# A change to a kernel

A Trainium2 kernel in raw Bass. Each change is traced through the code before it is run; then its result is given, and at the end why.

## The inputs

From the reference program:

~~~python
D_MODEL = 1024
BATCH = 1
SEQ = 1024
DEPTH = 1
DEC_BATCH = 8
DEC_SEQ = 8
PAST_LEN = 1024
PAGE_SIZE = 128
MIX_W = D_MODEL
ATTN_W = MIX_W // 2
POOL_W = MIX_W - ATTN_W
HEAD_DIM = 64
N_HEADS = ATTN_W // HEAD_DIM
N_KV_HEADS = 2
HEADS_PER_KV = N_HEADS // N_KV_HEADS
SCALE = HEAD_DIM ** -0.5
ROT_DIM = HEAD_DIM // 4
ROPE_THETA = 500000.0
CMP_LEN = 32
CMP_STRIDE = 16
CMP_HID = HEAD_DIM
SEL_BLOCK = 64
SEL_TOPN = 16
WINDOW = 512
Q_BLOCK = 128
FORCE_BONUS = 1000.0
POOL_WINDOWS = (2, 4, 8, 16)
N_POOL_GROUPS = len(POOL_WINDOWS)
POOL_CH = POOL_W // N_POOL_GROUPS
POOL_HIST = max(POOL_WINDOWS) - 1
N_MEM = 256
MEM_HEADS = 4
MEM_HEAD_DIM = 128
MEM_W = MEM_HEADS * MEM_HEAD_DIM
D_FF = 4 * D_MODEL
EPS = 1e-6
KV_W = 2 * N_KV_HEADS * HEAD_DIM
IN_SPLITS = (ATTN_W, ATTN_W + KV_W, ATTN_W + 2 * KV_W, ATTN_W + 3 * KV_W, ATTN_W + 3 * KV_W + 3 * N_HEADS)
N_IN = ATTN_W + 3 * KV_W + 3 * N_HEADS + POOL_W
kernel_name = 'nsa_pool_hybrid_decode_step'
~~~

The reference program's inputs, by name, type and shape:

~~~text
x_prompt: float32 [1, 1024, 1024]
x_sample: float32 [8, 8, 1024]
cache_cmp_kv: float32 [1, 80, 128, 2, 2, 64]
cache_sel_kv: float32 [1, 80, 128, 2, 2, 64]
cache_win_kv: float32 [1, 8, 512, 2, 2, 64]
state_pool: float32 [1, 8, 15, 512]
cache_mem_kv: float32 [1, 8, 256, 2, 4, 128]
page_table: int32 [8, 8]
mem_prompt: float32 [1, 256, 1024]
w_in: float32 [1, 1024, 1816]
pe_cmp: float32 [1, 2, 32, 64]
w_cmp1: float32 [1, 2, 2048, 64]
w_cmp2: float32 [1, 2, 64, 64]
w_pool: float32 [1, 4, 128, 128]
g_attn_out: float32 [1, 512]
pool_scale: float32 [1, 512]
w_out: float32 [1, 1024, 1024]
g_norm1: float32 [1, 1024]
g_norm2: float32 [1, 1024]
g_mem: float32 [1, 1024]
w_mq: float32 [1, 1024, 512]
w_mkv: float32 [1, 1024, 1024]
w_mo: float32 [1, 512, 1024]
g_norm3: float32 [1, 1024]
w_up: float32 [1, 1024, 4096]
w_down: float32 [1, 4096, 1024]
g_final: float32 [1024]
~~~

## The kernel

This version passes the check below. Parts that the changes do not touch are left out, as marked.

~~~python
from contextlib import ExitStack
import numpy as np
import concourse.bass as bass
from concourse import mybir
F32 = mybir.dt.float32
F32R = mybir.dt.float32r
I32 = mybir.dt.int32
ALU = mybir.AluOpType
ACT = mybir.ActivationFunctionType
AX = mybir.AxisListType
P = 128
DM = 1024
SEQ = 1024
# ... lines 14 to 17 left out
NH, NG, HPG, HD = 8, 2, 4, 64
KVW = 2 * NG * HD
C_Q, C_KC, C_KS, C_KW, C_GL, C_PI, C_END = 0, 512, 768, 1024, 1280, 1304, 1816
# ... lines 21 to 25 left out
NCH = SEQ // STRIDE
NCMP = NCH - 1
SELB = 64
NMEM, MH, MD = 256, 4, 128
DFF = 4096
PW = 512
HIST = 15
EPS = 1e-6
NT = SEQ // P + 1
KC = DM // P
NEG = -1e30
TOK = SEQ + DB * DT
def rows_of(i):
    return P if i < NT - 1 else DB * DT
class Phase:
# ... lines 41 to 43 left out
    def sb(self, name, shape, dt=F32, side=None):
        return self.ctx.enter_context(self.nc.sbuf_tensor(f"{self.tag}_{name}", shape, dt, side=side))
    def ps(self, name, shape):
        return self.ctx.enter_context(self.nc.psum_tensor(f"{self.tag}_{name}", shape, F32))
    def sem(self, name):
        s = self.nc.alloc_semaphore(f"{self.tag}_{name}")
        self.sems.append(s)
        return s
# ... lines 52 to 57 left out
        self.eng, self.sem, self.n = eng, sem, 0
# ... lines 59 to 62 left out
def project(nc, tag, tiles, x_of, gain, weight, width, y, store, s_st, t, ident, rope=None, table=None, wait_stores=True):
# ... lines 64 to 66 left out
    RAW = 4
    with ExitStack() as ctx:
        ph = Phase(nc, ctx, tag)
# ... lines 70 to 97 left out
        s_th = ph.sem("xT_hi_made")
        s_tl = ph.sem("xT_lo_made")
# ... lines 100 to 108 left out
        with nc.Block() as block:
# ... lines 110 to 142 left out
            def _(act):
# ... lines 144 to 157 left out
                def hi(j):
                    r = rows_of(tiles[j])
                    for h in range(2):
# ... lines 161 to 163 left out
                        nc.scalar.copy(xT_hi[:, j % 2, 4 * h:4 * h + 4, 0:r], psT[h][:, :, 0:r]).then_inc(s_th, 1)
# ... lines 165 to 183 left out
            def _(dve):
                chain = Chain(dve, s_dve)
                def scale_x(j):
                    r = rows_of(tiles[j])
                    dve.wait_ge(s_sum, j + 1)
                    nc.vector.tensor_scalar(stat[0:r, 1, j:j + 1], stat[0:r, 0, j:j + 1], 1.0 / DM, EPS,
                                            ALU.mult, ALU.add).then_inc(s_ms, 1)
# ... lines 191 to 194 left out
                def rotate(chain, j, i, r):
                    q = y[0:r, i, C_Q:C_Q + AW].rearrange("p (h d) -> p h d", d=HD)
                    k = y[0:r, i, C_KS:C_KS + 2 * KVW].rearrange("p (b u g d) -> p b u g d", b=2, u=2, g=NG)[:, :, 0]
                    for part in range(2):
# ... lines 199 to 216 left out
                        last = nc.vector.tensor_tensor(o2, tt[2], tt[3], ALU.add)
                        if part == 0:
                            chain(last)
                        else:
                            last.then_inc(s_rope, 1)
                    if j + 1 < n:
                        chain.eng.wait_ge(s_rope, j + 1)
                def lo(j):
                    r = rows_of(tiles[j])
                    for h in range(2):
                        dve.wait_ge(s_th, 2 * j + h + 1)
                        nc.vector.tensor_tensor(xT_lo[:, j % 2, 4 * h:4 * h + 4, 0:r], psT[h][:, :, 0:r],
                                                xT_hi[:, j % 2, 4 * h:4 * h + 4, 0:r].bitcast(F32),
                                                ALU.subtract).then_inc(s_tl, 1)
# ... lines 231 to 235 left out
                for c in range(KC):
                    dve.wait_ge(s_hi, c + 1)
                    nc.vector.scalar_tensor_tensor(w_lo[:, c, :], w_raw[:, c % RAW, :], gT[:, c:c + 1],
                                                   w_hi[:, c, :].bitcast(F32), ALU.mult, ALU.subtract).then_inc(s_lo, 1)
# ... lines 240 to 255 left out
            def _(pe):
                if table is not None:
                    pe.wait_ge(s_id, 16)
                def transposes(j):
                    r = rows_of(tiles[j])
                    pe.wait_ge(s_xn, j + 1)
                    for c in range(KC):
                        if j and c % 4 == 0:
                            pe.wait_ge(s_tl, 2 * (j - 1) + c // 4 + 1)
# ... lines 265 to 269 left out
                for j, i in enumerate(tiles):
                    r = rows_of(i)
                    pe.wait_ge(s_tl, 2 * (j + 1))
# ... lines 273 to 292 left out
def pool_mix(nc, t, ident, yp, mT, w_raw, s_w):
# ... lines 294 to 296 left out
    with ExitStack() as ctx:
        ph = Phase(nc, ctx, "mix")
# ... lines 299 to 315 left out
        with nc.Block() as block:
# ... lines 317 to 343 left out
            def _(act):
                for k in range(NT + 1):
                    act.wait_ge(s_tr, k + 1)
                    if k < NT - 1:
                        dst, src = ext[:, :, HIST + k * P:HIST + (k + 1) * P], psT[k % 2][:, :, :]
                        nc.scalar.copy(dst, src).then_inc(s_ext, 1)
                        continue
                    n = DT if k == NT - 1 else HIST
                    for g in range(4):
                        dst = samples[:, g, :, HIST:seq_len] if k == NT - 1 else samples[:, g, :, 0:HIST]
# ... lines 354 to 360 left out
            def _(dve):
# ... lines 362 to 365 left out
                for g in range(4):
# ... lines 367 to 377 left out
                    nc.vector.scalar_tensor_tensor(diff[:, g, SEQ:TOK].rearrange("p (b s) -> p b s", b=DB), tail,
                                                   1.0 / wide, samples[:, g, :, HIST:seq_len], ALU.mult,
                                                   ALU.subtract).then_inc(s_d, 1)
                    dve.wait_ge(s_d, g + 1)
def compress(nc, t, ident, table, o, ck_s, cv_s, ck_hi, ck_lo, cv_p, s_stored, n_stored):
# ... lines 383 to 385 left out
    RAW = 3
    with ExitStack() as ctx:
        ph = Phase(nc, ctx, "cmp")
# ... lines 389 to 402 left out
        psP = ph.ps("psP", [P, 2, 2, HD])
# ... lines 404 to 424 left out
        with nc.Block() as block:
            def load_pages(eng, first, queue_sem):
                for q in range(DB):
                    if q >= RAW:
                        eng.wait_ge(s_pair, 4 * (q - RAW + 1))
                    for n in range(first, PAST // PAGE, 2):
                        page = eng.value_load(table[0:1, q * DB + n:q * DB + n + 1], min_val=0,
                                              max_val=cache.shape[0] - 1)
                        dst = raw[pairs * (n % 2):pairs * (n % 2) + pairs, q % RAW, n // 2].rearrange("p r c d -> p (r c d)")
# ... lines 434 to 491 left out
            def _(act):
# ... lines 493 to 508 left out
                for q in range(n_seq + 3):
# ... lines 510 to 519 left out
                        act.wait_ge(s_z, q - 1)
                        nc.scalar.activation(z3[:, :, q - 2], z[:, :, q - 2], ACT.Square).then_inc(s_sq, 1)
                    if 0 <= q - 3 < n_seq:
                        act.wait_ge(s_cu, q - 2)
                        nc.scalar.activation(z3[:, :, q - 3], z3[:, :, q - 3], ACT.Exp,
# ... lines 525 to 531 stand in the diff
            def _(dve):
                chain = Chain(dve, s_dve)
                nc.vector.memset(z[:, :, :, :, NCMP:NCH], 0.0)
                def pair(q):
                    n = DB // 2
# ... lines 537 to 545 left out
                for q in range(n_seq + 3):
# ... lines 547 to 552 left out
                    if 0 <= q - 1 < n_seq:
                        dve.wait_ge(s_late, q)
                        for c in range(2):
                            m = nc.vector.scalar_tensor_tensor(z[:, c, q - 1, :, 0:NCMP], psU[(q - 1) % 2][0:HD, c, :, 0:NCMP],
                                                               pe_b[:, c:c + 1], late[:, c, :, :], ALU.add, ALU.add)
                        m.then_inc(s_z, 1)
                    if 0 <= q - 2 < n_seq:
                        w = z3[:, :, q - 2]
                        dve.wait_ge(s_sq, q - 1)
                        chain(nc.vector.tensor_scalar(w, w, 0.044715, 1.0, ALU.mult, ALU.add))
                        nc.vector.tensor_tensor(w, w, z[:, :, q - 2], ALU.mult).then_inc(s_cu, 1)
                    if 0 <= q - 3 < n_seq:
                        w = z3[:, :, q - 3]
                        dve.wait_ge(s_ex, q - 2)
                        chain(nc.vector.tensor_scalar(w, w, 1.0, None, ALU.add))
                        chain(nc.vector.reciprocal(w, w))
# ... lines 569 to 577 stand in the diff
S_CMP0 = N_SEL + N_WIN
S_COLS = S_CMP0 + NCH
N_MID = PAST // SELB - 2
def sample_attention(nc, t, ident, table, o, yq, q_rot, ck_s, cv_s, aT):
    R = NH * DT
    KV = 3
    with ExitStack() as ctx:
        ph = Phase(nc, ctx, "smp")
# ... lines 586 to 590 left out
        q_pair = ph.sb("q_pair", [R, 2, HPG, NG, HD])
        q_bd = ph.sb("q_bd", [P, 2, DB, R])
        sel = ph.sb("sel", [P, KV, PAST // P, KVW])
        win = ph.sb("win", [P, KV, WIN // P, KVW])
        new = ph.sb("new", [DT, KV, 2, KVW])
# ... lines 596 to 600 left out
        pT = ph.sb("pT", [P, 2, 15, R])
# ... lines 602 to 605 left out
        psO = ph.ps("psO", [R, P])
# ... lines 607 to 630 left out
        s_pt = ph.sem("probs_transposed")
        s_pq = ph.sem("pT_copied")
        s_o = ph.sem("output_multiplied")
# ... lines 634 to 653 left out
        with nc.Block() as block:
            def load_pages(eng, first, b, queue_sem):
                if b >= KV:
                    eng.wait_ge(s_o, b - KV + 1)
# ... lines 658 to 670 left out
            def _(pool):
# ... lines 672 to 675 left out
                nc.gpsimd.tensor_copy(q_pair[:, 1, :, :, 0:ROT],
                                      q_rot[0:R, i_s].rearrange("p (g h) e -> p h g e", g=NG)).then_inc(s_qp, 1)
# ... lines 678 to 689 left out
            def _(pe):
# ... lines 691 to 729 left out
                def prob_transposes(b):
                    pe.wait_ge(s_p, b + 1)
                    for v in range(2):
# ... lines 733 to 735 left out
                        m.then_inc(s_pt, 1)
                def values(b):
# ... lines 738 to 744 left out
                    m.then_inc(s_o, 1)
# ... lines 746 to 764 left out
            def _(act):
# ... lines 766 to 768 left out
                nc.scalar.activation(gate_tok[:, :], yq[0:R, i_s, C_GL:C_PI], ACT.Exp, scale=-1.0).then_inc(s_ge, 1)
# ... lines 770 to 792 left out
                for b in range(DB):
# ... lines 794 to 800 left out
                    act.wait_ge(s_pt, 2 * b + 1)
                    if b >= 2:
                        act.wait_ge(s_o, b - 1)
                    nc.scalar.copy(pT[:, b % 2, 0:8, :], psT[0][:, :].rearrange("p (m r) -> p m r", r=R)).then_inc(s_pq, 1)
                    act.wait_ge(s_pt, 2 * b + 2)
                    nc.scalar.copy(pT[0:DT, b % 2, 8:10, :], psT[1][0:DT, 0:2 * R].rearrange("p (m r) -> p m r", r=R))
                    nc.scalar.copy(pT[:, b % 2, 10:14, :], psT[1][:, 2 * R:6 * R].rearrange("p (m r) -> p m r", r=R))
                    nc.scalar.copy(pT[0:HD, b % 2, 14, :], psT[1][0:HD, 6 * R:7 * R]).then_inc(s_pq, 1)
# ... lines 809 to 812 left out
                dst = aT[:, :, SEQ:TOK].rearrange("d m (b s) -> d b m s", b=DB)
                nc.scalar.copy(dst[0:HD], src[:, :, :, 0])
                nc.scalar.copy(dst[HD:P], src[:, :, :, 1]).then_inc(s_af, 1)
                act.wait_ge(s_af, 1)
            @block.vector
            def _(dve):
# ... lines 819 to 824 left out
                for v in range(2):
                    dve.wait_ge(s_qt, v + 1)
                    src = psT[v][:, 0:HPG * R].rearrange("p (h b s) -> p b h s", h=HPG, b=DB)
                    for g in range(NG):
                        dst = q_bd[g * HD:(g + 1) * HD, v, :, g * 32:(g + 1) * 32].rearrange("p b (h s) -> p b h s", h=HPG)
                        nc.vector.tensor_copy(dst, src[g * HD:(g + 1) * HD]).then_inc(s_qb, 1)
                dve.wait_ge(s_c, 48)
                def cmp_max(b):
                    st, S = stat[:, b % 2], sc[:, b % 2]
                    dve.wait_ge(s_s, b + 1)
                    if b >= 2:
                        dve.wait_ge(s_pt, 2 * (b - 1))
                    flat = psS[:, :, :].rearrange("p a b -> p (a b)")
                    nc.vector.tensor_tensor(S, flat[:, 0:S_COLS], mask[:, :], ALU.add).then_inc(s_sm, 1)
# ... lines 839 to 847 left out
                def selection(b):
# ... lines 849 to 855 left out
                    whole, halves, total, drop = (imp[:, b % 2, x] for x in range(4))
# ... lines 857 to 878 left out
                def keep_outputs(b):
                    dve.wait_ge(s_o, b + 1)
                    for g in range(NG):
                        nc.vector.tensor_copy(a_rows[g * 32:(g + 1) * 32, b, :],
                                              psO[g * 32:(g + 1) * 32, g * HD:(g + 1) * HD]).then_inc(s_a, 1)
# ... lines 884 to 898 left out
def prompt_attention(nc, t, ident, yq, q_rot, ck_hi, ck_lo, cv_p, aT):
    LAG = 2
    n_tiles = NT - 1
    units = [(i, g) for i in range(n_tiles) for g in range(NG)]
# ... lines 903 to 907 left out
    base = [0]
    for u in range(len(units)):
        base.append(base[-1] + len(key_blocks(u)))
    def steps():
# ... lines 912 to 934 left out
        yield "drain", (len(units) - 1, 0)
    def cols_of(i):
        return (i + 1) * P, (min(i, WB - 1) + 1) * P
    with ExitStack() as ctx:
        ph = Phase(nc, ctx, "att")
        identR = ph.sb("identR", [P, P], F32R)
        n_mask = 2 * P + n_tiles * NCH
        masksR = ph.sb("masksR", [P, n_mask], F32R)
        causal, oldest = masksR[:, 0:P], masksR[:, P:2 * P]
        gate = ph.sb("gate", [P, n_tiles, NH, 3])
        q_dup = ph.sb("q_dup", [P, 2, NH, 2, HD])
        k_dup = ph.sb("k_dup", [P, 2, NG, 2, HD])
# ... lines 947 to 962 stand in the diff
            a = (512 * (n % 2), 2) if (i + 1) * P <= 512 else (0, 1)
            nwin = cols_of(i)[1]
            b = (512 * (n % 2), 512 * (n % 2) + nwin, 2) if nwin + NCH <= 512 else (0, WB * P, 1)
            return *a, *b
        s_c = ph.sem("constants_loaded")
        s_mr = ph.sem("masks_rounded")
        s_ge = ph.sem("gate_exp")
        s_g = ph.sem("gate_made")
        s_qd = ph.sem("queries_doubled")
        s_kd = ph.sem("keys_doubled")
# ... lines 973 to 979 stand in the diff
        s_mb = ph.sem("win_cmp_max_made")
        s_ea = ph.sem("sel_exp_made")
        s_eb = ph.sem("win_cmp_exp_made")
        s_f = ph.sem("factors_made")
# ... lines 984 to 1002 stand in the diff
                sp.dma_start(prob[:, 0, 0:n_mask], t["k_pmask"]).then_inc(s_c, 16)
            @block.gpsimd
            def _(pool):
                def double_keys(i):
                    if i:
                        pool.wait_ge(s_qt, 5 * (i - 1) + 1)
                    k = yq[:, i, C_KS:C_KS + 2 * KVW].rearrange("p (b u g d) -> p b u g d", b=2, u=2, g=NG)[:, :, 0]
                    for b in range(2):
                        m = nc.gpsimd.tensor_copy(k_dup[:, b], k[:, b].unsqueeze(2).broadcast_to([P, NG, 2, HD]))
                    m.then_inc(s_kd, 1)
                def double_queries(i):
                    if i:
                        pool.wait_ge(s_qt, 5 * i)
                    q = yq[:, i, C_Q:C_Q + AW].rearrange("p (h d) -> p h d", d=HD).unsqueeze(2)
# ... lines 1017 to 1022 left out
                for kind, arg in steps():
                    if kind == "prep" and arg[1] == 1 and arg[0] + 1 < n_tiles:
                        double_keys(arg[0] + 1)
                    if kind == "prep" and arg[1] == 4 and arg[0] + 1 < n_tiles:
                        double_queries(arg[0] + 1)
                    if kind == "scale":
                        (u, hh), (i, g) = arg, units[arg[0]]
                        n = HPG * u + hh
                        slot = n % (2 * HPG)
                        pool.wait_ge(s_f, n + 1)
                        if hh < HPG - 1:
# ... lines 1034 to 1040 left out
            @block.tensor
            def _(pe):
                def product(u, arg):
                    i, g = units[u]
                    c0, branch, kb = key_blocks(u)[arg]
# ... lines 1046 to 1059 stand in the diff
                pe.wait_ge(s_mr, 2)
                fill = 0
                for kind, arg in steps():
                    if kind in ("block", "prep"):
                        if fill >= len(psT):
                            pe.wait_ge(*drained[fill - len(psT)])
                        fill += 1
                    if kind == "prep":
                        i, s = arg
                        pe.wait_ge(s_kd if s == 0 else s_qd, i + 1)
                        for x in range(4):
                            src = k_dup[:, x // 2, x % 2] if s == 0 else q_dup[:, (s - 1) % 2, 4 * ((s - 1) // 2) + x]
                            m = nc.tensor.transpose(bank[kind, arg][:, x, :], src.rearrange("p a b -> p (a b)"), ident[:, :])
                        m.then_inc(s_qt, 1)
                    elif kind == "sel scores":
                        (u, hh), (i, g) = arg, units[arg[0]]
                        n = HPG * u + hh
                        h = HPG * g + hh
                        nsel, _ = cols_of(i)
                        pe.wait_ge(s_ql, 5 * i + (3 if g == 0 else 5))
# ... lines 1080 to 1112 left out
                    elif kind == "block":
                        u, b = arg
                        n = base[u] + b
                        c0, branch, _ = key_blocks(u)[b]
                        w = NCH if branch == 2 else P
                        if b == 0:
                            pe.wait_ge(s_pv, u + 1)
                            pe.wait_ge(s_pp, HPG * (u + 1))
# ... lines 1121 to 1123 left out
                        m.then_inc(s_pt, 1)
                        if b >= LAG:
                            product(u, b - LAG)
                    elif kind == "drain":
                        n_b = len(key_blocks(arg[0]))
                        for b in range(max(0, n_b - LAG), n_b):
                            product(arg[0], b)
            @block.scalar
            def _(act):
# ... lines 1133 to 1136 left out
                nc.scalar.activation(gate[:, :, :, :].rearrange("p i h j -> p i (h j)"), yq[:, 0:n_tiles, C_GL:C_PI],
                                     ACT.Exp, scale=-1.0).then_inc(s_ge, 1)
                for kind, arg in steps():
                    if kind == "prep":
                        i, s = arg
                        p = prep_no(arg)
                        act.wait_ge(s_qt, p + 1)
# ... lines 1144 to 1151 stand in the diff
                    elif kind == "sel exp":
                        (u, hh), (i, g) = arg, units[arg[0]]
                        n = HPG * u + hh
                        slot = n % (2 * HPG)
                        nsel, _ = cols_of(i)
# ... lines 1157 to 1160 left out
                    elif kind == "win exp":
                        (u, hh), (i, g) = arg, units[arg[0]]
                        n = HPG * u + hh
                        slot = n % (2 * HPG)
# ... lines 1165 to 1167 left out
                        nc.scalar.activation(prob[:, slot, P_WIN0:P_WIN0 + nwin], flatB[:, b0:b0 + nwin], ACT.Exp,
                                             bias=stat[:, slot, 2:3], accum_out=stat[:, slot, 6:7])
                        nc.scalar.activation(prob[:, slot, P_CMP0:P_COLS], flatB[:, b1:b1 + NCH], ACT.Exp,
                                             bias=stat[:, slot, 0:1], accum_out=stat[:, slot, 4:5]).then_inc(s_eb, 1)
                    elif kind == "block":
# ... lines 1173 to 1188 stand in the diff
                flat_gate = gate[:, :, :, :].rearrange("p i h j -> p (i h j)")
                dve.wait_ge(s_ge, 1)
                chain(nc.vector.tensor_scalar(flat_gate, flat_gate, 1.0, None, ALU.add))
                nc.vector.reciprocal(flat_gate, flat_gate).then_inc(s_g, 1)
                dve.wait_ge(s_g, 1)
                for kind, arg in steps():
                    if kind == "prep":
                        i, s = arg
# ... lines 1197 to 1206 stand in the diff
                                                    ALU.subtract).then_inc(s_ql, 1)
                        else:
                            q = qS[HD:P, (s - 1) % 2, 4 * ((s - 1) // 2):4 * ((s - 1) // 2) + 4, :]
                            nc.vector.scalar_tensor_tensor(q, bank[kind, arg][HD:P, :, :], SCALE, q.bitcast(F32), ALU.mult,
                                                           ALU.subtract).then_inc(s_ql, 1)
                    elif kind == "sel max":
                        (u, hh), (i, g) = arg, units[arg[0]]
                        n = HPG * u + hh
                        st = stat[:, n % (2 * HPG), :]
# ... lines 1216 to 1219 left out
                    elif kind == "win max":
                        (u, hh), (i, g) = arg, units[arg[0]]
                        n = HPG * u + hh
                        st = stat[:, n % (2 * HPG), :]
# ... lines 1224 to 1232 left out
                    elif kind == "scale":
                        (u, hh), (i, g) = arg, units[arg[0]]
                        n = HPG * u + hh
                        slot = n % (2 * HPG)
# ... lines 1237 to 1241 left out
                        nc.vector.tensor_tensor(st[:, 12:15], st[:, 8:11], gate[:, i, HPG * g + hh, :], ALU.mult
                                                ).then_inc(s_f, 1)
                        dve.wait_ge(s_f, n + 1)
                        if hh == HPG - 1:
                            nc.vector.tensor_scalar(prob[:, slot, 0:cols_of(i)[0]], prob[:, slot, 0:cols_of(i)[0]],
                                                    st[:, 13:14], None, ALU.mult).then_inc(s_pv, 1)
                    elif kind == "block":
# ... lines 1249 to 1265 stand in the diff
            sp.wait_ge(s_hi, c - 1)
            sp.wait_ge(s_lo, c - 1)
        sp.dma_start(raw[:, c % 2, 0:src.shape[-1]], src).then_inc(s_w[c % 2], 16)
def mix_out(nc, t, x_of, aT, mT, x, raw, s_w):
    with ExitStack() as ctx:
        ph = Phase(nc, ctx, "out")
# ... lines 1272 to 1280 left out
        acc = [[ph.ps(f"acc{k}{h}", [P, 512]) for h in range(2)] for k in range(2)]
        psN = [ph.ps(f"psN{k}", [P, 2]) for k in range(2)]
# ... lines 1283 to 1299 left out
        with nc.Block() as block:
# ... lines 1301 to 1368 left out
            def _(dve):
# ... lines 1370 to 1378 left out
                def lo(j):
                    r = rows_of(j)
                    dve.wait_ge(s_mh, j + 1)
                    nc.vector.tensor_tensor(m_lo[:, j % 2, :, 0:r], mixg[:, :, 0:r], m_hi[:, j % 2, :, 0:r].bitcast(F32),
                                            ALU.subtract).then_inc(s_ml, 1)
# ... lines 1384 to 1386 left out
                for c in range(KC):
                    dve.wait_ge(s_hi, c + 1)
                    nc.vector.tensor_tensor(w_lo[:, c, :], raw[:, c, :], w_hi[:, c, :].bitcast(F32),
                                            ALU.subtract).then_inc(s_lo, 1)
                dve.wait_ge(s_x, 16 * NT)
                for j in range(NT):
# ... lines 1393 to 1397 left out
                    nc.vector.tensor_scalar(stat[0:r, j, 0:2], psN[j % 2][0:r, :], 1.0 / AW, EPS, ALU.mult,
                                            ALU.add).then_inc(s_ms, 1)
                    dve.wait_ge(s_sd, j + 1)
                    chain(nc.vector.reciprocal(stat[0:r, j, 4:6], stat[0:r, j, 2:4]))
                    for h in range(2):
# ... lines 1403 to 1406 left out
                        nc.vector.scalar_tensor_tensor(xh, acc[1][h][0:r, :], stat[0:r, j, 5:6], xh, ALU.mult,
                                                       ALU.add).then_inc(s_y, 1)
def cross_attention(nc, t, ident, o, x):
# ... lines 1410 to 1412 left out
    R = MH * DT
    MEM = 3
    with ExitStack() as ctx:
        ph = Phase(nc, ctx, "cross")
# ... lines 1417 to 1436 left out
        pT_hi = ph.sb("pT_hi", [P, n_kb, MH, P], F32R)
        pT_lo = ph.sb("pT_lo", [P, n_kb, MH, P], F32R)
# ... lines 1439 to 1449 left out
        psO = ph.ps("psO", [P, 4, P])
# ... lines 1451 to 1465 left out
        s_th = ph.sem("xT_hi_made")
        s_tl = ph.sem("xT_lo_made")
# ... lines 1468 to 1471 left out
        s_ql = ph.sem("q_lo_made")
# ... lines 1473 to 1476 left out
        s_pt = ph.sem("probs_transposed")
        s_ph = ph.sem("pT_hi_made")
        s_pl = ph.sem("pT_lo_made")
        s_o = ph.sem("outputs_made")
# ... lines 1481 to 1491 left out
        s_oc = ph.sem("sample_outputs_copied")
# ... lines 1493 to 1499 left out
        with nc.Block() as block:
            @block.sync
            def _(sp):
# ... lines 1503 to 1505 left out
                for m in range(1, DB + 1):
# ... lines 1507 to 1509 left out
                    elif m > MEM:
                        sp.wait_ge(s_o, n_prompt + m - MEM)
# ... lines 1512 to 1518 left out
            def _(pe):
# ... lines 1520 to 1526 left out
                def q_products(j):
                    r = rows_of(j)
                    pe.wait_ge(s_tl, 2 * (j + 1))
                    if j:
                        pe.wait_ge(s_ql, j)
# ... lines 1532 to 1544 left out
                def scores(j):
                    pe.wait_ge(s_ql, j + 1)
# ... lines 1547 to 1553 left out
                def prob_transposes(j):
                    pe.wait_ge(s_p, j + 1)
                    pe.wait_ge(s_tl, 2 * (j + 2))
                    for kb in range(n_kb):
                        for h in range(MH):
                            m = nc.tensor.transpose(psT[kb][:, h, :], prob[:, h, kb * P:(kb + 1) * P], ident[:, :])
                        m.then_inc(s_pt, 1)
                def values(j):
# ... lines 1562 to 1570 left out
                    m.then_inc(s_o, 1)
# ... lines 1572 to 1604 left out
                def sample_keys(b):
                    pe.wait_ge(s_mem[(b + 1) % MEM], 16 * ((b + 1) // MEM + 1))
                    for kb in range(n_kb):
                        if b:
                            pe.wait_ge(s_kc, n_kb * (b - 1) + kb + 1)
# ... lines 1610 to 1623 left out
                def sample_prob_transposes(b):
# ... lines 1625 to 1632 left out
                    m.then_inc(s_pt, 1)
                def sample_values(b):
# ... lines 1635 to 1643 left out
                    m.then_inc(s_o, 1)
# ... lines 1645 to 1666 left out
                pe.wait_ge(s_oc, 1)
# ... lines 1668 to 1673 left out
            def _(act):
# ... lines 1675 to 1682 left out
                def x_hi(j):
                    r = rows_of(j)
                    for h in range(2):
# ... lines 1686 to 1688 left out
                        nc.scalar.copy(xT_hi[:, 4 * h:4 * h + 4, 0:r], psT[h][:, :, 0:r]).then_inc(s_th, 1)
# ... lines 1690 to 1699 left out
                for kb in range(n_kb):
                    act.wait_ge(s_mt, kb + 1)
                    nc.scalar.copy(kT_hi[:, kb], psT[kb][:, :, :]).then_inc(s_mh, 1)
# ... lines 1703 to 1714 left out
                for j in range(n_prompt):
# ... lines 1716 to 1724 left out
                    for kb in range(n_kb):
                        act.wait_ge(s_pt, n_kb * j + kb + 1)
                        nc.scalar.copy(pT_hi[:, kb], psT[kb][:, :, :]).then_inc(s_ph, 1)
                    q_copy(j + 1)
                    act.wait_ge(s_o, j + 1)
                    if j:
                        act.wait_ge(s_y, 2 * j)
                    nc.scalar.copy(oT_hi[:, :, :], psO[:, :, :]).then_inc(s_oh, 1)
# ... lines 1733 to 1736 left out
                def keys_copy(b):
                    for kb in range(n_kb):
                        act.wait_ge(s_kt, n_kb * b + kb + 1)
                        nc.scalar.copy(kT_s[:, b % 2, kb], psT[kb][:, :, :]).then_inc(s_kc, 1)
# ... lines 1741 to 1747 left out
                for b in range(DB):
                    if b + 1 < DB:
                        sample_exp(b + 1)
                    act.wait_ge(s_pt, n_kb * n_prompt + b + 1)
# ... lines 1752 to 1756 left out
                nc.scalar.copy(qm[0:r, :], psQ[0:r, :]).then_inc(s_oc, 1)
                act.wait_ge(s_ot, 1)
                nc.scalar.copy(oT_hi[:, :, 0:r], psO[:, :, 0:r]).then_inc(s_oh, 1)
            @block.vector
            def _(dve):
# ... lines 1762 to 1794 left out
                nc.vector.tensor_tensor(v_lo[:, :, :], mem[:, 0, :, AW:2 * AW], v_hi[:, :, :].bitcast(F32),
                                        ALU.subtract).then_inc(s_mlo, 1)
                x_lo(0)
                norm(1)
                def weight_lo(c):
                    src, whi, wlo = weights[c]
                    dve.wait_ge(s_hi, c + 1)
                    nc.vector.tensor_tensor(wlo, raw[:, c % 2, 0:src.shape[-1]], whi.bitcast(F32),
                                            ALU.subtract).then_inc(s_lo, 1)
# ... lines 1804 to 1807 left out
                for j in range(n_prompt):
# ... lines 1809 to 1820 left out
                    for kb in range(n_kb):
                        dve.wait_ge(s_ph, n_kb * j + kb + 1)
                        nc.vector.tensor_tensor(pT_lo[:, kb], psT[kb][:, :, :], pT_hi[:, kb].bitcast(F32),
                                                ALU.subtract).then_inc(s_pl, 1)
# ... lines 1825 to 1827 left out
                    nc.vector.tensor_tensor(oT_lo[:, :, :], psO[:, :, :], oT_hi[:, :, :].bitcast(F32),
                                            ALU.subtract).then_inc(s_ol, 1)
# ... lines 1830 to 1852 left out
                def own_heads(b):
                    dve.wait_ge(s_o, n_prompt + b + 1)
# ... lines 1855 to 1866 left out
                nc.vector.tensor_tensor(oT_lo[:, :, 0:r], psO[:, :, 0:r], oT_hi[:, :, 0:r].bitcast(F32),
                                        ALU.subtract).then_inc(s_ol, 1)
                add_y(i_s)
def mlp(nc, t, ident, x, y_of, s_st):
# ... lines 1871 to 1873 left out
    with ExitStack() as ctx:
        ph = Phase(nc, ctx, "mlp")
# ... lines 1876 to 1906 left out
        s_th = ph.sem("xT_hi_made")
        s_tl = ph.sem("xT_lo_made")
# ... lines 1909 to 1926 left out
        def steps():
# ... lines 1928 to 1931 left out
            for g in range(len(groups)):
                todo = [("final", i) for i in groups[g - 1]] if g else []
                todo += list(tile_steps(g + 1)) if g + 1 < len(groups) else []
                last = g == len(groups) - 1
# ... lines 1936 to 1952 left out
        drained = {}
        n_x = n_up = 0
        for kind, arg, n in plan:
            if kind == "x":
                n_x += 1
                drained[n] = (s_tl, n_x)
            elif kind == "f":
                n_up += 1
                drained[n] = (s_re, n_up)
            elif kind == "loop":
                for m in range(arg[1], arg[2]):
                    n_up += 1
                    drained[n + m - arg[1]] = (s_re, n_up)
# ... lines 1966 to 1969 left out
        with nc.Block() as block:
# ... lines 1971 to 1998 left out
            def _(pe):
# ... lines 2000 to 2007 left out
                def down(g, i, u, first=False, end=False):
# ... lines 2009 to 2011 left out
                    for k, tile in enumerate(groups[g]):
                        r = rows_of(tile)
                        for half in range(2):
                            if first and g:
                                pe.wait_ge(s_acc, 6 * (g - 1) + 2 * k + half + 1)
                            for n_pass, (a, b) in enumerate(((h_hi, dn_hi), (h_hi, dn_lo), (h_lo, dn_hi))):
                                last = nc.tensor.matmul(acc[k][half][0:r, :], a[:, u % 2, at:at + r],
# ... lines 2019 to 2021 left out
                    last.then_inc(s_dn, 1)
                n_t = 0
                for kind, arg, n in plan:
                    if kind in ("x", "f") and n >= 2:
                        pe.wait_ge(*drained[n - 2])
# ... lines 2027 to 2035 left out
                    elif kind == "f":
                        g, i, u = arg
                        if i + u == g * n_f:
                            pe.wait_ge(s_tl, 6 * (g + 1))
# ... lines 2040 to 2052 left out
            def _(act):
# ... lines 2054 to 2091 left out
                for kind, arg, n in plan:
# ... lines 2093 to 2095 left out
                    elif kind == "x":
# ... lines 2097 to 2103 left out
                        nc.scalar.copy(xT_hi[:, g % 2, 4 * h:4 * h + 4, k * P:k * P + r], src).then_inc(s_th, 1)
# ... lines 2105 to 2117 left out
            def _(dve):
                chain = Chain(dve, s_dve)
                n_s = n_t = 0
                def rms(which, i):
# ... lines 2122 to 2124 left out
                    nc.vector.tensor_scalar(st[:, 1:2], st[:, 0:1], 1.0 / DM, EPS, ALU.mult, ALU.add).then_inc(s_ms, 1)
# ... lines 2126 to 2128 left out
                def up_part(i, u):
                    k, a = u % 4 // PF, u % PF
                    dve.wait_ge(s_uh, i + (u + 1))
                    nc.vector.tensor_tensor(up_lo[:, u % 2], up_raw[:, k, :, a * P:(a + 1) * P],
                                            up_hi[:, u % 2].bitcast(F32), ALU.subtract).then_inc(s_ul, 1)
                def down_part(i, u):
                    k, a = u % 4 // PF, u % PF
                    dve.wait_ge(s_dh, i + (u + 1))
                    nc.vector.tensor_tensor(dn_lo[:, u % 2], dn_raw[:, k, a, :], dn_hi[:, u % 2].bitcast(F32),
                                            ALU.subtract).then_inc(s_dl, 1)
                def hidden(g, i, u):
# ... lines 2140 to 2151 left out
                    nc.vector.tensor_tensor(h_lo[:, u % 2, 0:w], h_2[:, 0:w], h_hi[:, u % 2, 0:w].bitcast(F32),
                                            ALU.subtract).then_inc(s_hl, 1)
# ... lines 2154 to 2156 left out
                for kind, arg, n in plan:
# ... lines 2158 to 2166 left out
                    elif kind == "x":
                        g, i, h = arg
                        r = rows_of(i)
                        dve.wait_ge(s_th, n_t + 1)
# ... lines 2171 to 2173 left out
                        nc.vector.tensor_tensor(xT_lo[sl], src, xT_hi[sl].bitcast(F32), ALU.subtract).then_inc(s_tl, 1)
# ... lines 2175 to 2182 left out
                    elif kind == "end":
                        g = arg[0]
                        for k, i in enumerate(groups[g]):
                            r = rows_of(i)
                            for half in range(2):
# ... lines 2188 to 2190 left out
                                nc.vector.tensor_tensor(xh, acc[k][half][0:r, :], xh, ALU.add).then_inc(s_acc, 1)
# ... lines 2192 to 2236 left out
def build(nc, t, o):
    with ExitStack() as ctx:
# ... lines 2239 to 2259 left out
        aT = mixed.sb("aT", [P, 4, TOK], side="right")
        yq_scope = top.ctx.enter_context(ExitStack())
        ys = Phase(nc, yq_scope, "proj")
        yq = ys.sb("yq", [P, NT, C_PI])
        q_rot = ys.sb("q_rot", [P, NT, NH, ROT])
        with ExitStack() as c2:
            def store_kv(eng, sem, i):
# ... lines 2267 to 2272 left out
                for name, c in (("cmp", C_KC), ("sel", C_KS), ("win", C_KW)):
                    if i < NT - 1:
                        dst = o[f"p_{name}_kv"][0, 0].rearrange("n u g d -> n (u g d)")
# ... lines 2276 to 2278 left out
                        eng.dma_start(dst[at:at + P, :], yq[:, i, c:c + KVW]).then_inc(sem, 16)
                        n += 1
                    elif name != "win":
                        dst = o[f"s_{name}_kv"][0].rearrange("b n u g d -> (b n) (u g d)")
                        eng.dma_start(dst, yq[0:DB * DT, i, c:c + KVW]).then_inc(sem, 16)
                        n += 1
                    else:
                        dst = o["s_win_kv"][0].rearrange("b n u g d -> b n (u g d)")
                        for b in range(DB):
                            eng.dma_start(dst[b, WIN - DT:WIN, :], yq[b * DT:b * DT + DT, i, c:c + KVW]).then_inc(sem, 16)
                        n += DB
                return n
            cs = Phase(nc, c2, "rope").sb("cs", [P, NT, ROT])
            n_kv_stores = project(nc, "qkv", all_tiles, x_of, t["g_norm1"][0], t["w_in"][0][:, 0:C_PI], C_PI, yq, store_kv,
                    stored[2], t, ident, rope=(q_rot, cs),
                                  wait_stores=False)
        with ExitStack() as c3:
# ... lines 2296 to 2302 stand in the diff
                cv_s = ph.sb("cv_s", [HD, DB, P])
                compress(nc, t, ident, table, o, ck_s, cv_s, ck_hi, ck_lo, cv_p, stored[2], n_kv_stores)
                sample_attention(nc, t, ident, table, o, yq, q_rot, ck_s, cv_s, aT)
            prompt_attention(nc, t, ident, yq, q_rot, ck_hi, ck_lo, cv_p, aT)
# ... lines 2307 to 2348 left out
~~~

## The check

Each version is built for the chip and then run in the instruction-level simulator with its race detector on. The run must end, and the outputs must be finite and agree with the reference within bounds. A version can fail by a data race, a semaphore race, a deadlock, NaN or inf, wrong values, a read of memory that it has not written, or a refusal by the build. The simulator fills memory that was never written with NaN and refuses most reads of bytes that still belong to an earlier tile. The race detector takes semaphore waits and drains, with what follows from them, as order. Queue order serves between TensorE's matmuls and transposes, except in the row-tile case below; on another engine it does not order a compute instruction's write after an earlier compute instruction's read, whatever the distance. It also counts as data races, when nothing orders them, two engines on one PSUM bank and 32-partition quadrant, reads included; two matmuls from different row tiles of one tiling mode into one bank and quadrant; and two Pool instructions in which different Q7 cores both read or both write the same 16 partitions, the cores being counted from each operand's start partition. A wait on an engine's compute instruction covers its earlier compute instructions. Most reads of SBUF or PSUM bytes last written under another tensor's name are refused, padding included.

## Change 1, to the kernel above

~~~diff
--- before.py
+++ after.py
@@ -525,7 +525,7 @@
                                              scale=-2.0 * 0.7978845608028654).then_inc(s_ex, 1)
                 act.wait_ge(s_out, 1)
                 nc.scalar.copy(ck_hi[:, :, :], psP[:, 0, :, :])
-                nc.scalar.copy(cv_p[0:NCMP, :, 0:HD], psP[0:NCMP, 1, :, :])
+                nc.scalar.copy(cv_p[0:NCMP, :, :], psP[0:NCMP, 1, :, :])
                 nc.scalar.copy(cv_s[:, 0:4, :], psV[0][:, :, :])
                 nc.scalar.copy(cv_s[:, 4:8, :], psV[1][:, :, :]).then_inc(s_fin, 1)
             @block.vector
@@ -569,9 +569,7 @@
                         nc.vector.tensor_tensor(w, w, z[:, :, q - 3], ALU.mult).then_inc(s_ge, 1)
                 dve.wait_ge(s_fin, 1)
                 nc.vector.tensor_copy(ck_s[:, :, :], psT[0][:, :, :].rearrange("p a b -> p (a b)").rearrange("p (b n) -> p b n", b=DB))
-                nc.vector.tensor_tensor(ck_lo[:, :, :], psP[:, 0, :, :], ck_hi[:, :, :].bitcast(F32), ALU.subtract)
-                chain(nc.vector.tensor_tensor(cv_p[0:NCMP, :, HD:P], psP[0:NCMP, 1, :, :],
-                                              cv_p[0:NCMP, :, 0:HD].bitcast(F32), ALU.subtract))
+                chain(nc.vector.tensor_tensor(ck_lo[:, :, :], psP[:, 0, :, :], ck_hi[:, :, :].bitcast(F32), ALU.subtract))
 N_SEL = PAST + DT
 N_WIN = WIN + DT
 S_WIN0 = N_SEL
@@ -947,16 +945,13 @@
         qS = ph.sb("qS", [P, 2, NH, P], F32R)
         k_hi = ph.sb("k_hi", [P, 2, NG, SEQ], F32R)
         k_lo = ph.sb("k_lo", [P, 2, NG, SEQ], F32R)
-        v_st = ph.sb("v_st", [P, 2, n_tiles, NG, P], F32R)
         prob = ph.sb("prob", [P, 2 * HPG, P_COLS])
         stat = ph.sb("stat", [P, 2 * HPG, 16])
-        pT_hi = ph.sb("pT_hi", [P, LAG + 1, 4 * P], F32R)
-        pT_lo = ph.sb("pT_lo", [P, LAG + 1, 4 * P], F32R)
-        other = ph.sb("other", [P, 2, P])
+        pT = ph.sb("pT", [P, LAG + 1, 4 * P])
         psA = ph.ps("psA", [P, 2, 512])
         psB = ph.ps("psB", [P, 2, 512])
         psT = [ph.ps(f"psT{k}", [P, 4, P]) for k in range(3)]
-        psO = ph.ps("psO", [P, 4, P])
+        psO = ph.ps("psO", [HD, HPG, P])
         flatA = psA[:, :, :].rearrange("p a b -> p (a b)")
         flatB = psB[:, :, :].rearrange("p a b -> p (a b)")
         def places(i, n):
@@ -973,7 +968,6 @@
         s_qt = ph.sem("prep_transposed")
         s_qh = ph.sem("prep_hi_made")
         s_ql = ph.sem("prep_lo_made")
-        s_vh = ph.sem("value_hi_made")
         s_sa = ph.sem("sel_scores_made")
         s_sb = ph.sem("win_cmp_scores_made")
         s_ma = ph.sem("sel_max_made")
@@ -984,19 +978,21 @@
         s_pv = ph.sem("probs_scaled_by_vector")
         s_pp = ph.sem("probs_scaled_by_pool")
         s_pt = ph.sem("probs_transposed")
-        s_th = ph.sem("pT_hi_made")
-        s_tl = ph.sem("pT_lo_made")
+        s_ta = ph.sem("pT_copied_by_scalar")
+        s_tv = ph.sem("pT_copied_by_vector")
         s_o = ph.sem("unit_output_made")
-        s_oc = ph.sem("other_halves_copied")
-        s_od = ph.sem("output_drained")
+        s_oa = ph.sem("odd_heads_drained_by_scalar")
+        s_ov = ph.sem("even_heads_drained_by_vector")
         s_dve = ph.sem("vector_chain")
         def prep_no(arg):
             return 5 * arg[0] + arg[1]
+        def copied(n):
+            return (s_tv, n // 2 + 1) if n % 2 else (s_ta, n // 2 + 1)
         bank, drained = {}, []
         for kind, arg in steps():
             if kind in ("block", "prep"):
                 bank[kind, arg] = psT[len(drained) % len(psT)]
-                drained.append((s_tl, base[arg[0]] + arg[1] + 1) if kind == "block" else (s_ql, prep_no(arg) + 1))
+                drained.append(copied(base[arg[0]] + arg[1]) if kind == "block" else (s_ql, prep_no(arg) + 1))
         with nc.Block() as block:
             @block.sync
             def _(sp):
@@ -1046,14 +1042,14 @@
                     n = base[u] + arg
                     last = arg == len(key_blocks(u)) - 1
                     rows = NCMP if branch == 2 else P
-                    val = cv_p[0:NCMP, g, :] if branch == 2 else v_st[:, branch, kb, g, :]
-                    pe.wait_ge(s_th, n + 1)
+                    c_v = C_KS + branch * KVW + NG * HD + g * HD
+                    val = cv_p[0:NCMP, g, :] if branch == 2 else yq[:, kb, c_v:c_v + HD]
+                    pe.wait_ge(*copied(n))
                     if arg == 0 and u:
-                        pe.wait_ge(s_od, u)
+                        pe.wait_ge(s_oa, u)
+                        pe.wait_ge(s_ov, u)
                     out = psO[:, :, :].rearrange("p a b -> p (a b)")
-                    nc.tensor.matmul(out, val, pT_hi[0:rows, n % (LAG + 1), :], start=(arg == 0), stop=False)
-                    pe.wait_ge(s_tl, n + 1)
-                    m = nc.tensor.matmul(out, val, pT_lo[0:rows, n % (LAG + 1), :], start=False, stop=last)
+                    m = nc.tensor.matmul(out, val, pT[0:rows, n % (LAG + 1), :], start=(arg == 0), stop=last)
                     if last:
                         m.then_inc(s_o, 1)
                 pe.wait_ge(s_c, 16)
@@ -1144,8 +1140,6 @@
                         if s == 0:
                             dst = k_hi[:, :, :, i * P:(i + 1) * P]
                             nc.scalar.copy(dst, bank[kind, arg][:, :, :].rearrange("p (b g) t -> p b g t", b=2)).then_inc(s_qh, 1)
-                            v = yq[:, i, C_KS:C_KS + 2 * KVW].rearrange("p (b u g d) -> p b u g d", b=2, u=2, g=NG)[:, :, 1]
-                            nc.scalar.copy(v_st[:, :, i, :, 0:HD], v).then_inc(s_vh, 1)
                         else:
                             dst = qS[:, (s - 1) % 2, 4 * ((s - 1) // 2):4 * ((s - 1) // 2) + 4, :]
                             nc.scalar.mul(dst, bank[kind, arg][:, :, :], SCALE).then_inc(s_qh, 1)
@@ -1173,16 +1167,16 @@
                         u, b = arg
                         n = base[u] + b
                         w = NCH if key_blocks(u)[b][1] == 2 else P
-                        act.wait_ge(s_pt, n + 1)
-                        nc.scalar.copy(pT_hi[0:w, n % (LAG + 1), :], bank[kind, arg][0:w].rearrange("p a b -> p (a b)")).then_inc(s_th, 1)
+                        if n % 2 == 0:
+                            act.wait_ge(s_pt, n + 1)
+                            nc.scalar.copy(pT[0:w, n % (LAG + 1), :], bank[kind, arg][0:w].rearrange("p a b -> p (a b)")
+                                           ).then_inc(s_ta, 1)
                     elif kind == "drain":
                         u = arg[0]
+                        i, g = units[u]
                         act.wait_ge(s_o, u + 1)
-                        if u:
-                            act.wait_ge(s_od, u)
-                        halves = psO[:, :, :].rearrange("p (m e) t -> p e m t", e=2)
-                        nc.scalar.copy(other[0:HD], halves[HD:P, 0])
-                        nc.scalar.copy(other[HD:P], halves[0:HD, 1]).then_inc(s_oc, 1)
+                        nc.scalar.copy(aT[HD:P, 2 * g:2 * g + 2, i * P:(i + 1) * P],
+                                       psO[:, :, :].rearrange("p (m e) t -> p e m t", e=2)[:, 1]).then_inc(s_oa, 1)
             @block.vector
             def _(dve):
                 chain = Chain(dve, s_dve)
@@ -1197,10 +1191,6 @@
                         p = prep_no(arg)
                         dve.wait_ge(s_qh, p + 1)
                         if s == 0:
-                            dve.wait_ge(s_vh, i + 1)
-                            v = yq[:, i, C_KS:C_KS + 2 * KVW].rearrange("p (b u g d) -> p b u g d", b=2, u=2, g=NG)[:, :, 1]
-                            nc.vector.tensor_tensor(v_st[:, :, i, :, HD:P], v, v_st[:, :, i, :, 0:HD].bitcast(F32),
-                                                    ALU.subtract)
                             nc.vector.tensor_tensor(k_lo[:, :, :, i * P:(i + 1) * P],
                                                     bank[kind, arg][:, :, :].rearrange("p (b g) t -> p b g t", b=2),
                                                     k_hi[:, :, :, i * P:(i + 1) * P].bitcast(F32),
@@ -1249,17 +1239,16 @@
                         u, b = arg
                         n = base[u] + b
                         w = NCH if key_blocks(u)[b][1] == 2 else P
-                        dve.wait_ge(s_th, n + 1)
-                        nc.vector.tensor_tensor(pT_lo[0:w, n % (LAG + 1), :], bank[kind, arg][0:w].rearrange("p a b -> p (a b)"),
-                                                pT_hi[0:w, n % (LAG + 1), :].bitcast(F32), ALU.subtract).then_inc(s_tl, 1)
+                        if n % 2:
+                            dve.wait_ge(s_pt, n + 1)
+                            nc.vector.tensor_copy(pT[0:w, n % (LAG + 1), :], bank[kind, arg][0:w].rearrange("p a b -> p (a b)")
+                                                  ).then_inc(s_tv, 1)
                     elif kind == "drain":
                         u = arg[0]
                         i, g = units[u]
-                        dve.wait_ge(s_oc, u + 1)
-                        halves = psO[:, :, :].rearrange("p (m e) t -> p e m t", e=2)
-                        dst = aT[:, 2 * g:2 * g + 2, i * P:(i + 1) * P]
-                        nc.vector.tensor_tensor(dst[0:HD], halves[0:HD, 0], other[0:HD], ALU.add)
-                        nc.vector.tensor_tensor(dst[HD:P], halves[HD:P, 1], other[HD:P], ALU.add).then_inc(s_od, 1)
+                        dve.wait_ge(s_o, u + 1)
+                        nc.vector.tensor_copy(aT[0:HD, 2 * g:2 * g + 2, i * P:(i + 1) * P],
+                                              psO[:, :, :].rearrange("p (m e) t -> p e m t", e=2)[:, 0]).then_inc(s_ov, 1)
 def split_weight_loads(sp, raw, srcs, s_w, s_hi, s_lo):
     for c, src in enumerate(srcs):
         if c >= 2:
@@ -2296,7 +2285,7 @@
             ph = Phase(nc, c3, "ckv")
             ck_hi = ph.sb("ck_hi", [P, NG, NCH], F32R)
             ck_lo = ph.sb("ck_lo", [P, NG, NCH], F32R)
-            cv_p = ph.sb("cv_p", [HD, NG, P], F32R)
+            cv_p = ph.sb("cv_p", [HD, NG, HD])
             with ExitStack() as c4:
                 ph = Phase(nc, c4, "ckv_s")
                 ck_s = ph.sb("ck_s", [P, DB, NCH])
~~~

### Trace

1. The hunks, in order.
- Compress, ScalarE: the copy from `psP[0:NCMP, 1]` now fills all of `cv_p[0:NCMP, :, :]`.
- Compress, VectorE: the low half of `cv_p` goes; `chain` moves to the `ck_lo` subtraction.
- Buffers: `v_st`, `pT_hi`, `pT_lo`, `other` go; `pT` [128, 3, 512] fp32 comes; `psO` becomes [64, 4, 128].
- Semaphores: `s_vh`, `s_th`, `s_tl`, `s_oc`, `s_od` go; `s_ta`, `s_tv`, `s_oa`, `s_ov` and `copied(n)` come; `drained` uses `copied`.
- `product`: one fp32 matmul, values read straight from `yq` or `cv_p`, waits on `copied(n)`, `s_oa`, `s_ov`.
- ScalarE prep: the `v_st` copy goes.
- ScalarE block: copies even n into `pT`; drain copies odd heads from `psO` to `aT[HD:P]`.
- VectorE prep: the `s_vh` wait and the `v_st` subtraction go.
- VectorE block: copies odd n into `pT`; drain copies even heads from `psO` to `aT[0:HD]`.
- `build`: `cv_p` becomes [64, 2, 64] fp32.

2. `cv_p`. The destination `cv_p[0:63, :, :]` is [63, 2, 64] and the source `psP[0:63, 1]` is [63, 2, 64], so the shapes match. `product` reads `cv_p[0:NCMP, g, :]`, rows 0 to 62, all written by that copy. Row 63 is never read.

3. End of compress on VectorE. `dve.wait_ge(s_fin, 1)` still stands before both remaining instructions. `s_fin` rides on ScalarE's last copy and covers the earlier `ck_hi` and `cv_p` copies, so VectorE reads `psP` after ScalarE has left it. `chain` is still on the last VectorE instruction. The body of `Chain` is left out.

4. The index `c_v`. The old view was `yq[:, i, 768:1280]` as (b u g d) at u = 1, so the offset is 768 + 256b + 128 + 64g. The new `c_v = C_KS + branch * KVW + NG * HD + g * HD` gives 896 for branch 0, g 0; 960 for g 1; 1152 and 1216 for branch 1. The largest end is 1280, below `C_PI` = 1304. The offsets agree, and `project` wrote these bytes under the name `yq` in an earlier phase.

5. Matmul operands. The stationary `val` is [128, 64] or [63, 64] in SBUF, starting at partition 0. The moving `pT[0:rows, slot, :]` is [rows, 512] in SBUF, fp32 like `val`. The output is [64, 512] fp32: 512 × 4 = 2048 bytes, exactly one bank, within the one-bank rule that the Trainium skill gives in "PSUM — Partial Sum Buffer". `start=(arg == 0)` opens each unit's group, and no other group uses that bank. For the compressed block, `w` = 64 rows of `pT` are written and 63 are read. PSUM use stays 2 + 2 + 3 + 1 = 8 banks, and SBUF use shrinks.

6. The counts in `copied(n)`. ScalarE copies n = 0, 2, 4 and raises `s_ta` to 1, 2, 3; `copied(0)` = (`s_ta`, 1), `copied(4)` = (`s_ta`, 3). VectorE copies n = 1, 3, 5 and raises `s_tv` to 1, 2, 3; `copied(1)` = (`s_tv`, 1), `copied(5)` = (`s_tv`, 3). For any last n, n // 2 + 1 is the rank of that copy on its engine. Each semaphore has one incrementing engine, so each wait is met by one increment only.

7. Reuse of `psT` banks. PE waits on `drained[fill - 3]` before refilling a bank. For a block that is `copied(n)`, raised by the only reader of that bank. One engine now reads each block bank, where two did before. Prep banks keep `s_qh` then `s_ql`; VectorE's `dve.wait_ge(s_qh, p + 1)` stays, and `s_ql` still rides on the `k_lo` subtraction.

8. Reuse of `pT` slots. Does copy n overwrite slot n % 3 while product n − 3 still reads it? Block b issues its transposes, increments `s_pt`, then `product(u, b - 2)`. So product n − 3 is issued at block n − 1, before the transposes of block n. Take n = 3: product 0 follows the transposes of block 2, the transposes of block 3 follow, and VectorE waits `s_pt >= 4`. A wait on a TensorE instruction covers its earlier ones, so product 0 is done. Across units the last two products are issued at "drain"; their place relative to the next unit's blocks is set in `steps()`, whose body is left out. The wait value `s_pt, n + 1` is unchanged for even n, and odd n gets the same form.

9. PE rewriting `psO`. At `arg == 0` of unit u ≥ 1, PE waits `s_oa >= u` and `s_ov >= u`. Each is incremented once per drain, on the copy that reads `psO`. Unit 1 waits for 1 and 1, unit 15 for 15 and 15. Both readers of unit u − 1 finish before the `start` matmul. No cycle forms: drain u needs only `s_o >= u + 1`, which PE raises before these waits.

10. Head layout. With (m e), e = 2, head 2m + e of group g goes to `aT[.., 2g + m, ..]`, even heads to partitions 0 to 63, odd heads to 64 to 127. The old code put `halves[.., 0]` into `dst[0:HD]` and `halves[.., 1]` into `dst[HD:P]`, the same mapping. ScalarE reads partitions 0 to 63 and writes 64 to 127; the removed `other[HD:P]` copy from `halves[0:HD, 1]` had the same shift. The two `aT` writes touch disjoint partitions.

11. The two drains against each other. ScalarE runs `act.wait_ge(s_o, u + 1)` and then reads `psO[...][:, 1]`. VectorE runs `dve.wait_ge(s_o, u + 1)` and then reads `psO[...][:, 0]`. `psO` is one bank on partitions 0 to 63, quadrants 0 and 1. ScalarE reads columns 128 to 255 and 384 to 511; VectorE reads columns 0 to 127 and 256 to 383; both on all 64 partitions. The old code ordered them: `dve.wait_ge(s_oc, u + 1)` came after ScalarE's copies, and the diff removes it. Is there a new order? Only PE waits on `s_oa` and `s_ov`. An order through PE would need an increment issued after those waits, which belong to unit u + 1's first product, and the drain branches hold no such wait. At u = 15 there is no later unit at all: the final `yield "drain"` closes both streams with the two copies released by `s_o` = 16. The Trainium skill, in "PSUM — Partial Sum Buffer", states that a ScalarE read and a VectorE read of one bank and quadrant collide even on disjoint columns, and the check counts this pair as a data race. Both engines read the same bank and quadrants with nothing between them.

12. Removed waits. `act.wait_ge(s_od, u)` guarded `other`, which is gone. `s_vh` guarded `v_st`, also gone. `s_oc` alone carried a second duty, the PSUM order of step 11.

13. Weighing. Shapes, indices, semaphore counts and buffer reuse close. No printed operand breaks a stated hardware rule. The unordered reads of `psO` by ScalarE and VectorE stand on every schedule: likely at drain 0, when `s_o` reaches 1, and certainly at drain 15. The forecast is a data race by PSUM bank conflict on `psO`.

Verdict before the run: it fails with a data race (chance of passing: 4 in 100).

### Result

The version failed with a data race.

~~~text
PsumBankConflict: PSUM bank conflict (core 0): Activation READ(att_psO) and the earlier DVE READ(att_psO) both use PSUM bank 7, partitions 0-31, and nothing orders them: the earlier instruction is DVE instruction #571 and engine Activation is only synchronized with DVE instructions through #566.
Prior Instruction I-8783 : DVE TensorCopy wait:S[att_unit_output_made]>=1 out=[dt.float32@mixed_aT_set:[[4352, 64], [1088, 2], [1, 128]]] in=[dt.float32@att_psO_set:[[512, 64], [256, 2], [1, 128]]]  update:S[att_even_heads_drained_by_vector]++1
Current Instruction I-8124 : ACT TensorCopy wait:S[att_unit_output_made]>=1 out=[dt.float32@mixed_aT_set+278528:[[4352, 64], [1088, 2], [1, 128]]] in=[dt.float32@att_psO_set+128:[[512, 64], [256, 2], [1, 128]]]  update:S[att_odd_heads_drained_by_scalar]++1
~~~

## Trying a fix

Step 11 found this fault. Both instructions carry `att_unit_output_made` >= 1, so they are drain 0: VectorE's even-head copy (#571) and ScalarE's odd-head copy (`att_psO_set+128`), in bank 7. ScalarE is synchronized with VectorE only through #566. One drain must wait for the other.

~~~diff
--- before.py
+++ after.py
@@ -1247,5 +1247,5 @@
                         u = arg[0]
                         i, g = units[u]
-                        dve.wait_ge(s_o, u + 1)
+                        dve.wait_ge(s_oa, u + 1)
                         nc.vector.tensor_copy(aT[0:HD, 2 * g:2 * g + 2, i * P:(i + 1) * P],
                                               psO[:, :, :].rearrange("p (m e) t -> p e m t", e=2)[:, 0]).then_inc(s_ov, 1)
~~~

ScalarE raises `s_oa` to u + 1 on its own read of `psO`, after its wait on `s_o`, so VectorE reads behind both the product and ScalarE. PE still awaits both drains. ScalarE's drain waits for nothing from VectorE's, so no cycle forms there. What remains is a second fault: an order between the engines that the removed `s_th` waits may have given to left-out lines. That risk looks small. Chance of passing: 88 in 100.

The patched version passed the check.

The run confirms that `dve.wait_ge(s_oa, u + 1)` orders the two reads of `psO`, in the simulator only; the patched version was not run on a chip. It cures the fault and gives up the overlap of the two drains. PE still waits on `s_oa` and `s_ov`, though the second now implies the first. ScalarE's drain could wait for `s_ov` >= u + 1 instead, with VectorE's drain back on `s_o`; that was not run, and the two drains waiting for each other would deadlock. The forecast's risk in left-out lines was a guess, and no such fault showed.

## Why change 1 failed

The rule comes from the Trainium skill, "PSUM — Partial Sum Buffer": two engines may not access one bank and quadrant at once, reads and disjoint columns included. In the passing kernel `dve.wait_ge(s_oc, u + 1)` put VectorE behind ScalarE's copies.

On a chip the two reads can collide if they overlap in time: that page reports status 1004 and mostly wrong data for colliding readers (not run here).

The trace in hindsight. Step 11 decided it, and its column ranges match both access patterns in the message. Step 12's "alone" is too strong: the removed `dve.wait_ge(s_th, n + 1)` also kept VectorE behind ScalarE on a block's `psT` bank, though by step 7 only one engine now reads each such bank, so that order is not missed. The result settles the doubt in step 13, "likely at drain 0": the conflict comes at `s_o` = 1. Step 8 rested on the left-out body of `steps()` for reuse across units, step 3 on the left-out `Chain`. The patched version keeps the `pT`, `c_v` and `cv_p` lines unchanged and passes, which settles those in the simulator only. The trace named no second fault, and the run showed none.

To carry over. When the evacuation of one PSUM bank is split between ScalarE and VectorE and both touch the same 32-partition quadrant, check that waits put one engine's copy behind the other's, since a shared wait on the matmul orders neither reader against the other. For each removed wait, check whether it also kept two engines' accesses, reads included, to one bank and quadrant apart.
